# A change to a kernel

A Trainium2 kernel in Tile. Each change is traced through the code before it is run; then its result is given, and at the end why.

## The inputs

From the reference program:

~~~python
D_MODEL = 1024
BATCH = 1
SEQ = 1024
DEPTH = 1
N_META = 16
CHUNK = 128
RET_HEADS = 4
RET_DK = 128
RET_DV = 128
DSA_HEADS = 8
DSA_DH = 64
IDX_HEADS = 8
IDX_DH = 64
TOPK_MAX = 256
D_FF = 4 * D_MODEL
N_BUCKETS = 32
MAX_DISTANCE = 128
ROPE_BASE = 10000.0
EPS = 1e-6
NEG = -1e30
RET_W = RET_HEADS * RET_DV
DSA_W = DSA_HEADS * DSA_DH
D_MIX = RET_W + DSA_W
COL_SIZES = (RET_HEADS * RET_DK, RET_HEADS * RET_DK, RET_W, RET_W,
             DSA_W, DSA_DH, DSA_DH, IDX_HEADS * IDX_DH, IDX_DH, IDX_HEADS)
D_IN = sum(COL_SIZES)
SPLIT_POINTS = tuple(int(v) for v in np.cumsum(COL_SIZES)[:-1])
kernel_name = "hymba_retention_dsa_hybrid"
_drawn_inputs = setup_inputs
def setup_inputs(seed: int = 0) -> dict:
    key = jax.random.key(seed)
    ks = jax.random.split(key, 12)
    f32 = jnp.float32
    nrm = lambda k, s: jax.random.normal(k, s, dtype=f32)
    return {
        "x": nrm(ks[0], (BATCH, SEQ, D_MODEL)),
        "meta_tokens": nrm(ks[1], (N_META, D_MODEL)),
        "norm1_w": 1.0 + 0.02 * nrm(ks[2], (DEPTH, D_MODEL)),
        "w_in": nrm(ks[3], (DEPTH, D_MODEL, D_IN)) * D_MODEL ** -0.5,
        "ret_norm_w": 1.0 + 0.02 * nrm(ks[4], (DEPTH, RET_W)),
        "q_norm_w": 1.0 + 0.02 * nrm(ks[5], (DEPTH, DSA_DH)),
        "k_norm_w": 1.0 + 0.02 * nrm(ks[6], (DEPTH, DSA_DH)),
        "rel_bias": 0.5 * nrm(ks[7], (N_BUCKETS, DSA_HEADS)),
        "w_out": nrm(ks[8], (DEPTH, D_MIX, D_MODEL)) * D_MIX ** -0.5,
        "norm2_w": 1.0 + 0.02 * nrm(ks[9], (DEPTH, D_MODEL)),
        "w_ff1": nrm(ks[10], (DEPTH, D_MODEL, D_FF)) * D_MODEL ** -0.5,
        "w_ff2": nrm(ks[11], (DEPTH, D_FF, D_MODEL)) * D_FF ** -0.5,
    }
def setup_inputs(seed=0):
    import zlib
    import numpy as np
    out = dict(_drawn_inputs(seed))
    spreads = {}
    factors = {'norm1_w': 2.797, 'ret_norm_w': 6.895, 'q_norm_w': 8.0, 'k_norm_w': 8.0, 'norm2_w': 3.298}
    for name, (base, spread) in spreads.items():
        noise = np.random.default_rng([zlib.crc32(name.encode()), seed]).standard_normal(out[name].shape)
        drawn = base * np.exp(spread * noise) if base else spread * noise
        out[name] = __import__('jax').numpy.asarray(drawn.astype(out[name].dtype))
    for name, factor in factors.items():
        out[name] = (out[name] * factor).astype(out[name].dtype)
    return out
~~~

## The kernel

This version passes the check below. Parts that the changes do not touch are left out, as marked.

~~~python
from contextlib import ExitStack
import numpy as np
import concourse.bass as bass
import concourse.tile as tile
from concourse import mybir
from concourse._compat import with_exitstack
F32 = mybir.dt.float32
F32R = mybir.dt.float32r
BF = mybir.dt.bfloat16
I32 = mybir.dt.int32
AF = mybir.ActivationFunctionType
ALU = mybir.AluOpType
PSUM = bass.MemoryType.PSUM
DRAM = bass.MemoryType.DRAM
D = 1024
T = 1024
NM = 16
NB = 8
NK = NM + T
FF = 4096
NF = FF // 128
EPS = 1e-6
BIG = 1e30
TOPK = 256
RQ, RK, RV, RG, DQ, DK, DV, IQ, IK, IW = 0, 512, 1024, 1536, 2048, 2560, 2624, 2688, 3200, 3264
WIN = 272
WB = 9
SCRATCH = 1024
def shape_constants():
# ... lines 30 to 48 left out
    gam = [float(np.exp(lg[h] * 128)) for h in range(4)]
    L = WIN + 127
# ... lines 51 to 54 left out
    hot = np.zeros((32, L), np.float32)
    hot[bucket, np.arange(L)] = -1.0
    hot[31] += 1.0
    ident = np.eye(128, dtype=np.float32)
    pack = np.concatenate([a.reshape(128, -1) for a in (cos, sin, dec, vec)], axis=1)
    return ident, np.ascontiguousarray(pack), hot, gam
def chunks(n, c0=0):
    k = -(-n // 512)
    out = []
    for j in range(k):
        a, b = (n * j // k) // 2 * 2, (n * (j + 1) // k) // 2 * 2
        out.append((c0 + a, b - a))
    return out
@with_exitstack
def layer(ctx, tc, x, meta, norm1_w, w_in, ret_w, q_w, k_w, rel, w_out, norm2_w, w1, w2,
          ident_d, pack_d, hot_d, out, gam, dbg=None):
    nc = tc.nc
    dbg = dbg or (lambda name, ap: None)
    const = ctx.enter_context(tc.tile_pool(name="const", bufs=1))
    wp = ctx.enter_context(tc.tile_pool(name="wp", bufs=1))
    small = ctx.enter_context(tc.tile_pool(name="small", bufs=2))
    keep = ExitStack()
    kp_ = keep.enter_context(tc.tile_pool(name="keep", bufs=1, side="right"))
    stage = ExitStack()
    big = stage.enter_context(tc.tile_pool(name="p1", bufs=1))
    pp = ctx.enter_context(tc.tile_pool(name="pp", bufs=2, space=PSUM))
    dr = ctx.enter_context(tc.tile_pool(name="dr", bufs=1, space=DRAM))
    def psA():
        return pp.tile([128, 512], F32, tag="A", name="psA", bufs=3)
    def psB():
        return pp.tile([128, 512], F32, tag="R", name="psB", bufs=5)
    psC = psD = psB
    def page(name):
        return big.tile([128, 4, 512], F32R, tag="pg", name=name, bufs=8)
    nbuf = {"row": 3, "jk": 2}
    def row(name):
        return big.tile([128, NK], F32, tag="row", name=name, bufs=nbuf["row"])
    jk = {}
    def junk():
        return jk["act"]
    def junk_v():
        return jk["dve"]
    def bcast(src, n):
        return bass.AP(tensor=src.tensor, offset=src.offset, ap=[[0, 128], [1, n]])
    ident = const.tile([128, 128], F32, name="ident")
    nc.sync.dma_start(ident, ident_d)
    nrow = const.tile([128, D], F32, name="nrow", tag="nrow")
    nc.sync.dma_start(nrow, bcast(norm1_w, D))
    nhalf = const.tile([128, 9], F32, name="nhalf")
    nc.vector.memset(nhalf, -0.5)
    epst = {}
    for f in (1.0, 4.0, 64.0):
        epst[f] = const.tile([128, 9], F32, name=f"eps{int(f)}")
        nc.vector.memset(epst[f], EPS * f)
    def rsqrt(ms, k, f=1.0, P=128):
        y = small.tile([128, k], F32, name="rs_y", tag=f"rsy{k}", bufs=6)
        nc.gpsimd.tensor_tensor(y[:P], ms, epst[f][:P, :k], op=ALU.add)
        nc.gpsimd.tensor_tensor(y[:P], y[:P], nhalf[:P, :k], op=ALU.pow)
        return y
    def norm_T(src, P, dst):
        ss = small.tile([128, 1], F32, name="ss")
        nc.scalar.activation(junk()[:P, :D], src, AF.Square, scale=D ** -0.5, accum_out=ss[:P])
        r = rsqrt(ss[:P], 1, 1.0, P)
        u = row("u")
        nc.vector.scalar_tensor_tensor(u[:P, :D], src, r[:P], nrow[:P], op0=ALU.mult, op1=ALU.mult)
        for dg in range(2):
            tp = psB().rearrange("p (a b) -> p a b", a=4)
            for a in range(4):
                d = 4 * dg + a
                nc.tensor.transpose(tp[:, a, :P], u[:P, 128 * d:128 * d + 128], ident[:P, :P])
            hi, lo = dst(dg)
            nc.scalar.activation(hi, tp[:, :, :P], AF.Copy)
            nc.vector.tensor_tensor(lo, tp[:, :, :P], hi.bitcast(F32), op=ALU.subtract)
    ikh = big.tile([128, NK], F32R, name="ikh")
    ikl = big.tile([128, NK], F32R, name="ikl")
    iqt = [big.tile([128, 8, 128], F32R, name=f"iq{k}") for k in range(2)]
    for e in ("act", "dve", "top"):
        jk[e] = big.tile([128, NK], BF, name=f"jk_{e}")
    uth = [[page(f"uh{t}{g}") for g in range(2)] for t in range(2)]
    utl = [[page(f"ul{t}{g}") for g in range(2)] for t in range(2)]
    umh = const.tile([128, 8, NM], F32R, name="umh")
    uml = const.tile([128, 8, NM], F32R, name="uml")
    def load_x(b):
        xt = row("xt")
        nc.sync.dma_start(xt[:, :D], x[128 * b:128 * b + 128, :])
        return xt
    def split(raw, n, eng=None):
        hi = wp.tile([128, n], F32R, tag="wh", name="wh", bufs=WB)
        lo = wp.tile([128, n], F32R, tag="wl", name="wl", bufs=WB)
        shp = hi if len(raw.shape) == 2 else hi.rearrange("p (a b) -> p a b", a=raw.shape[1])
        shl = lo if len(raw.shape) == 2 else lo.rearrange("p (a b) -> p a b", a=raw.shape[1])
        nc.scalar.activation(shp, raw, AF.Copy)
        (eng or nc.gpsimd).tensor_tensor(shl, raw, shp.bitcast(F32), op=ALU.subtract)
        return hi, lo
    def load_cols(src, slices, d0=0, nd=8, eng=None):
        n = sum(w for _, w in slices)
        hs, ls = [], []
        for d in range(d0, d0 + nd, 2):
            raw = wp.tile([128, 2, n], F32, tag="wr", name="wr", bufs=3)
            w = slices[0][1]
            step = slices[1][0] - slices[0][0] if len(slices) > 1 else 0
            if len(slices) > 2:
                for j in range(2):
                    a = bass.AP(tensor=src.tensor, offset=src[128 * (d + j):, slices[0][0]:].offset,
                                ap=[[src.shape[1], 128], [step, len(slices)], [1, w]])
                    nc.sync.dma_start(raw[:, j].rearrange("p (s w) -> p s w", w=w), a)
            else:
                c = 0
                for s, w in slices:
                    nc.sync.dma_start(raw[:, :, c:c + w],
                                      src[128 * d:128 * d + 256, s:s + w].rearrange("(j p) w -> p j w", p=128))
                    c += w
            for j in range(2):
                h, l = split(raw[:, j], n, eng)
                hs.append(h)
                ls.append(l)
        return hs, ls
    def u_sl(b, d):
        if b == 8:
            return umh[:, d, :], uml[:, d, :]
        o = 128 * (b % 4)
        return uth[b // 4][d // 4][:, d % 4, o:o + 128], utl[b // 4][d // 4][:, d % 4, o:o + 128]
    def proj(ps, b, hs, ls, c0, n):
        P = NM if b == 8 else 128
        for d in range(8):
            uh, ul = u_sl(b, d)
            wh, wl = hs[d][:, c0:c0 + n], ls[d][:, c0:c0 + n]
            nc.tensor.matmul(ps[:P, :n], uh, wh, start=d == 0, stop=False)
            nc.tensor.matmul(ps[:P, :n], ul, wh, start=False, stop=False)
            nc.tensor.matmul(ps[:P, :n], uh, wl, start=False, stop=d == 7)
    def do_norm1(b):
        if b == 8:
            xm = row("xt")
            nc.sync.dma_start(xm[:NM, :D], meta)
            norm_T(xm[:NM, :D], NM, lambda g: (umh[:, 4 * g:4 * g + 4, :], uml[:, 4 * g:4 * g + 4, :]))
        else:
            o = 128 * (b % 4)
            xt = load_x(b)
            norm_T(xt[:, :D], 128, lambda g: (uth[b // 4][g][:, :, o:o + 128], utl[b // 4][g][:, :, o:o + 128]))
    NS = 200
    kn = kp_.tile([128, 9, 64], F32, name="kn")
    vv = kp_.tile([128, 9, 128], F32R, name="vv")
    absw = const.tile([128, NB, 8], F32, name="absw")
    sgnw = const.tile([128, NB, 8], F32, name="sgnw")
    w8 = const.tile([128, NB, 8], F32, name="w8")
    kss = const.tile([128, 9], F32, name="kss")
    nc.vector.memset(kss, 1.0)
    def small_proj(b, hs, ls):
        P = NM if b == 8 else 128
        ps = psA()
        proj(ps, b, hs, ls, 0, NS)
        s = big.tile([128, NS], F32, name="smp", tag="smp", bufs=3)
# ... lines 207 to 216 left out
        return s
    def stacks(tp, n, k0, hi, lo, sign):
        k = slice(k0, k0 + n)
        for a in (slice(0, 64), slice(64, 128)):
            nc.scalar.activation(hi[a, k], tp[0:64, :n], AF.Copy, scale=sign)
        for a in (slice(0, 64), slice(64, 128)):
            nc.vector.scalar_tensor_tensor(lo[a, k], tp[0:64, :n], sign, hi[0:64, k].bitcast(F32),
                                           op0=ALU.mult, op1=ALU.subtract)
    def key_T(srcs, k0, hi, lo, sign=1.0):
        tp = psB()
        n = 0
        for s, P in srcs:
            nc.tensor.transpose(tp[0:64, n:n + P], s, ident[:P, :P])
            n += P
        stacks(tp, n, k0, hi, lo, sign)
    ncol = [NM + 128 * (i + 1) for i in range(NB)]
    sc = [None] * NB
    def sc_tile(i, shape, dt, name):
        return kp_.tile(shape, dt, tag=f"sc{i}", name=name)
    def load_small():
        sh, sl = [], []
        lo8 = big.tile([128, 8, NS], F32R, tag="pk", name="wsl")
        for g in range(4):
            raw = wp.tile([128, 2, NS], F32, tag="wr", name="wrs", bufs=3)
            for c, w0, w in ((0, IK, 72), (72, DK, 128)):
                nc.sync.dma_start(raw[:, :, c:c + w], w_in[256 * g:256 * g + 256, w0:w0 + w].rearrange("(j p) w -> p j w", p=128))
            for j in range(2):
                hi = big.tile([128, NS], F32R, tag=("t1", "t2", "ro", "qkT")[g], name="wsh", bufs=2)
                lo = lo8[:, 2 * g + j]
                nc.scalar.activation(hi, raw[:, j], AF.Copy)
                nc.gpsimd.tensor_tensor(lo, raw[:, j], hi.bitcast(F32), op=ALU.subtract)
                sh.append(hi)
                sl.append(lo)
        return sh, sl
    def index_q(b):
        ps = psA()
        proj(ps, b, ih, il, 0, 512)
        nat = wp.tile([128, 512], F32, tag="rl", name="nat", bufs=2)
        nc.scalar.activation(nat, ps, AF.Copy, scale=0.125)
        tp = psB()
        for c in range(4):
            nc.tensor.transpose(tp[:, 128 * c:128 * c + 128], nat[:, 128 * c:128 * c + 128], ident)
        st = iqt[b % 2]
        t4 = tp.rearrange("p (c n) -> p c n", c=4)
        q4 = st.rearrange("p (c e) n -> p c e n", e=2)
        for e in range(2):
            a, z = (slice(0, 64), slice(64, 128)) if e == 0 else (slice(64, 128), slice(0, 64))
            nc.scalar.activation(q4[a, :, e], t4[a], AF.Copy)
            nc.vector.tensor_tensor(q4[z, :, e], t4[a], q4[a, :, e].bitcast(F32), op=ALU.subtract)
        return st
    def index(i, st):
        sc[i] = sc_tile(i, [128, ncol[i]], F32, "sc")
        for h in range(8):
            for c0, w in chunks(ncol[i]):
                dst = sc[i][:, c0:c0 + w]
                ps = psC()
                nc.tensor.matmul(ps[:, :w], st[:, h], ikh[:, c0:c0 + w], start=True, stop=False)
                nc.tensor.matmul(ps[:, :w], st[:, h], ikl[:, c0:c0 + w], start=False, stop=True)
                r = big.tile([128, 512], F32, tag="oh", name="rl", bufs=3)
                nc.scalar.activation(r[:, :w], ps[:, :w], AF.Relu, scale=absw[:, i, h:h + 1])
                if h == 0:
                    nc.vector.tensor_scalar(dst, r[:, :w], sgnw[:, i, h:h + 1], None, op0=ALU.mult)
                else:
                    nc.vector.scalar_tensor_tensor(dst, r[:, :w], sgnw[:, i, h:h + 1], dst, op0=ALU.mult, op1=ALU.add)
        diag = sc[i][:, ncol[i] - 128:]
        nc.gpsimd.affine_select(diag, diag, pattern=[[-1, 128]], compare_op=ALU.is_ge, fill=-BIG,
                                base=0, channel_multiplier=1)
    do_norm1(0)
    sh, sl = load_small()
    do_norm1(1)
    do_norm1(8)
    ih, il = load_cols(w_in, [(IQ, 512)])
    s8 = small_proj(8, sh, sl)
    key_T([(s8[:NM, 0:64], NM)], 0, ikh, ikl)
    for b in range(NB):
        if b + 2 < NB:
            do_norm1(b + 2)
        sb = small_proj(b, sh, sl)
        key_T([(sb[:, 0:64], 128)], NM + 128 * b, ikh, ikl)
        if b:
            index(b, index_q(b))
    sc[0] = sc_tile(0, [128, ncol[0]], F32, "sc")
    pk = big.tile([128, pack_d.shape[1]], F32, name="pk", tag="pk")
    nc.sync.dma_start(pk, pack_d)
    cosT = pk[:, 0:576].rearrange("p (b c) -> p b c", b=9)
    sinT = pk[:, 576:1152].rearrange("p (b c) -> p b c", b=9)
    decT = pk[:, 1152:1664].rearrange("p (h c) -> p h c", h=4)
    vecs = pk[:, 1664:1676].rearrange("p (k h) -> p k h", k=3)
    kgain = const.tile([128, 64], F32, name="kgain")
    nc.sync.dma_start(kgain, bcast(k_w, 64))
    qgain = const.tile([128, 64], F32, name="qgain")
    nc.sync.dma_start(qgain, bcast(q_w, 64))
    rgain = big.tile([128, 512], F32, name="rgain")
    nc.sync.dma_start(rgain, bcast(ret_w, 512))
    dbg("sc7", sc[7])
    yrd = dr.tile([128, NB, 512], F32, name="yrd")
    qd = dr.tile([128, NB, 512], F32, name="qd")
    def rotate(ps, P, b, nqk, name):
        src = ps[:P, 0:128 * nqk].rearrange("p (q s c) -> p q s c", q=nqk, s=2)
        t1 = big.tile([128, 2, 2, 64], F32, name="t1", tag="t1", bufs=2)
        t2 = big.tile([128, 2, 2, 64], F32, name="t2", tag="t2", bufs=2)
        nc.vector.tensor_tensor(t1[:P, :nqk], src, cosT[:P, b, None, None, :].to_broadcast([P, nqk, 2, 64]), op=ALU.mult)
        nc.vector.tensor_tensor(t2[:P, :nqk], src, sinT[:P, b, None, None, :].to_broadcast([P, nqk, 2, 64]), op=ALU.mult)
        ro = big.tile([128, 2, 2, 64], F32, name="ro", tag="ro", bufs=2)
        nc.gpsimd.tensor_tensor(ro[:P, :nqk, 0], t1[:P, :nqk, 0], t2[:P, :nqk, 1], op=ALU.subtract)
        nc.gpsimd.tensor_tensor(ro[:P, :nqk, 1], t1[:P, :nqk, 1], t2[:P, :nqk, 0], op=ALU.add)
        return ro.rearrange("p q s c -> p q (s c)")
    for h in range(4):
        hs, ls = load_cols(w_in, [(RQ + 128 * h, 128), (RK + 128 * h, 128), (RV + 128 * h, 128), (RG + 128 * h, 128)])
        ps = psA()
        proj(ps, 8, hs, ls, 128, 256)
        km = rotate(ps, NM, 8, 1, "km")
        vm = big.tile([128, 128], F32, name="vm", tag="vz", bufs=2)
        nc.scalar.activation(vm[:NM], ps[:NM, 128:256], AF.Copy, scale=vecs[:NM, 2, h:h + 1])
        pd = psD()
        nc.tensor.matmul(pd[:, 0:128], km[:NM, 0], vm[:NM], start=True, stop=True)
        S = big.tile([128, 128], F32, name="S", tag="S", bufs=2)
        nc.scalar.activation(S, pd[:, 0:128], AF.Copy)
        for t in range(2):
            ssr = small.tile([128, 4], F32, name="ssr")
            oh = big.tile([128, 4, 128], F32, name="oh", tag="oh", bufs=3)
            fg = big.tile([128, 4, 128], F32, name="fg", tag="fg", bufs=2)
            for q in range(4):
                c = 4 * t + q
                ps = psA()
                proj(ps, c, hs, ls, 0, 512)
                ro = rotate(ps, 128, c, 2, "ro")
                vz = big.tile([128, 128], F32, name="vz", tag="vz", bufs=2)
                nc.scalar.activation(vz, ps[:, 256:384], AF.Copy, scale=vecs[:, 1, h:h + 1])
                th = big.tile([128, 128], F32, name="th", tag="th", bufs=2)
                nc.scalar.activation(th, ps[:, 384:512], AF.Tanh, scale=0.5)
                gs = big.tile([128, 128], F32, name="gs", tag="gs", bufs=2)
                nc.vector.tensor_tensor(gs, ps[:, 384:512], rgain[:, 128 * h:128 * h + 128], op=ALU.mult)
                nc.vector.scalar_tensor_tensor(fg[:, q], th, 1.0, gs, op0=ALU.add, op1=ALU.mult)
                tp = psB()
                nc.tensor.transpose(tp[:, 0:128], ro[:, 0], ident)
                nc.tensor.transpose(tp[:, 128:256], ro[:, 1], ident)
                qkT = big.tile([128, 256], F32, name="qkT", tag="qkT", bufs=2)
                nc.scalar.activation(qkT, tp[:, 0:256], AF.Copy)
                p1 = psD()
                nc.tensor.matmul(p1[:, 0:128], qkT[:, 128:256], qkT[:, 0:128], start=True, stop=True)
                if c < 7:
                    nc.tensor.matmul(p1[:, 128:256], ro[:, 1], vz, start=True, stop=True)
                sm = big.tile([128, 128], F32, name="sm", tag="sm", bufs=2)
                nc.vector.tensor_tensor(sm, p1[:, 0:128], decT[:, h], op=ALU.mult)
                p2 = psD()
                nc.tensor.matmul(p2[:, 0:128], sm, vz, start=True, stop=False)
                nc.tensor.matmul(p2[:, 0:128], qkT[:, 0:128], S, start=False, stop=True)
                if c < 7:
                    Sn = big.tile([128, 128], F32, name="S", tag="S", bufs=2)
                    nc.vector.scalar_tensor_tensor(Sn, S, gam[h], p1[:, 128:256], op0=ALU.mult, op1=ALU.add)
                    S = Sn
                nc.scalar.activation(oh[:, q], p2[:, 0:128], AF.Copy, scale=vecs[:, 0, h:h + 1])
                nc.scalar.activation(junk()[:, :128], oh[:, q], AF.Square, scale=2.0 * 128.0 ** -0.5, accum_out=ssr[:, q:q + 1])
            r = rsqrt(ssr, 4, 4.0)
            for q in range(4):
                nc.vector.scalar_tensor_tensor(oh[:, q], oh[:, q], r[:, q:q + 1], fg[:, q], op0=ALU.mult, op1=ALU.mult)
            nc.sync.dma_start(yrd[:, 4 * t:4 * t + 4, 128 * h:128 * h + 128], oh)
            dbg(f"yr{h}{t}", oh.rearrange("p a b -> p (a b)"))
    hs, ls = load_cols(w_in, [(DQ, 512)])
    for b in range(NB):
        ps = psA()
        proj(ps, b, hs, ls, 0, 512)
        p3 = ps.rearrange("p (h c) -> p h c", h=8)
        sq = wp.tile([128, 8, 64], F32, tag="rl", name="sq", bufs=2)
        nc.scalar.activation(sq, p3, AF.Square)
        ssq = small.tile([128, 8], F32, name="ssq")
        nc.vector.tensor_reduce(ssq, sq, axis=mybir.AxisListType.X, op=ALU.add)
        r = rsqrt(ssq, 8, 64.0)
        qn = wp.tile([128, 8, 64], F32, tag="rl", name="qn", bufs=2)
        nc.vector.tensor_tensor(qn, p3, r[:, :, None].to_broadcast([128, 8, 64]), op=ALU.mult)
        nc.gpsimd.tensor_tensor(qn, qn, qgain[:, None, :].to_broadcast([128, 8, 64]), op=ALU.mult)
        nc.sync.dma_start(qd[:, b], qn.rearrange("p a b -> p (a b)"))
    def count_ge(g, cand, cnt):
        for j, i in enumerate(g):
            nc.vector.tensor_scalar(junk_v()[:, :ncol[i]], sc[i], cand[:, j:j + 1], 0.0, op0=ALU.is_ge, op1=ALU.add,
                                    accum_out=cnt[:, j:j + 1])
    def count_sign(g, cand, cnt):
        for j, i in enumerate(g):
            nc.scalar.activation(jk["top"][:, :ncol[i]], sc[i], AF.Sign, scale=-1.0, bias=cand[:, j:j + 1],
                                 accum_out=cnt[:, j:j + 1])
    def topk(g, on_act):
        k = len(g)
        def st(name, dt, bufs=2):
            return small.tile([128, k], dt, name=name, tag=f"{name}{g[0]}", bufs=bufs)
        zero = st("tz", F32, 1)
        nc.vector.memset(zero, 0.0)
        cnt = st("tcnt", F32)
        count_ge(g, zero, cnt)
        t0 = st("tt", I32)
# ... lines 407 to 441 left out
        for j, i in enumerate(g):
            n = ncol[i]
            Tj = thr[:, j:j + 1]
            need = small.tile([128, 1], F32, name="need")
            nc.vector.tensor_scalar(junk_v()[:, :n], sc[i], Tj, 0.0, op0=ALU.is_gt, op1=ALU.add, accum_out=need)
            nc.vector.tensor_scalar(need, need, -1.0, float(TOPK), op0=ALU.mult, op1=ALU.add)
            eq = big.tile([128, NK], BF, tag="eq", name="eq", bufs=1)
# ... lines 449 to 455 left out
            nc.gpsimd.affine_select(diag, diag, pattern=[[-1, 128]], compare_op=ALU.is_ge, fill=BIG,
                                    base=0, channel_multiplier=1)
    runs = [topk([6, 7], True), topk([1, 2, 3, 4, 5], False)]
    while runs:
        for g in list(runs):
            try:
                next(g)
            except StopIteration:
                runs.remove(g)
    nc.gpsimd.memset(sc[0], 0.0)
    nc.gpsimd.affine_select(sc[0][:, NM:], sc[0][:, NM:], pattern=[[-1, 128]], compare_op=ALU.is_ge, fill=BIG,
                            base=0, channel_multiplier=1)
    dbg("mk7", sc[7])
    dbg("mk1", sc[1])
    stage.close()
    up = ctx.enter_context(tc.tile_pool(name="up", bufs=1))
    knh = up.tile([128, NK], F32R, name="knh")
    knl = up.tile([128, NK], F32R, name="knl")
    bias = up.tile([128, 8, WIN], F32, name="bias")
    u2h = [[up.tile([128, 4, 512], F32R, name=f"vh0{g}") for g in range(2)], None]
    u2l = [[up.tile([128, 4, 512], F32R, name=f"vl0{g}") for g in range(2)], None]
    big = stage.enter_context(tc.tile_pool(name="p2", bufs=1))
    nbuf.update(row=8)
    jk["act"] = big.tile([128, D], BF, name="jk_act2")
    kr = rsqrt(kss, 9)
    for b in range(9):
        P = NM if b == 8 else 128
        nc.vector.scalar_tensor_tensor(kn[:P, b], kn[:P, b], kr[:P, b:b + 1], kgain[:P], op0=ALU.mult, op1=ALU.mult)
    key_T([(kn[:NM, 8], NM)], 0, knh, knl, -1.0)
    for t in range(2):
        key_T([(kn[:, b], 128) for b in range(4 * t, 4 * t + 4)], NM + 512 * t, knh, knl, -1.0)
    L = hot_d.shape[1]
    hot = big.tile([32, L], F32, tag="hp", name="hot", bufs=2)
    nc.sync.dma_start(hot, hot_d)
    relt = big.tile([32, 8], F32, name="relt")
    nc.sync.dma_start(relt, rel)
    gd = dr.tile([128, 8, L], F32, name="gd")
    for h in range(8):
        ps = psB()
        nc.tensor.matmul(ps[:, :L], relt[:, h:h + 1].to_broadcast([32, 128]), hot, start=True, stop=True)
        gt = row("gt")
        nc.scalar.activation(gt[:, :L], ps[:, :L], AF.Copy)
        nc.sync.dma_start(gd[:, h], gt[:, :L])
    gap = gd[:]
    nc.sync.dma_start(bias, bass.AP(tensor=gap.tensor, offset=gap.offset + 127, ap=[[8 * L - 1, 128], [L, 8], [1, WIN]]))
    dbg("bias", bias.rearrange("p a b -> p (a b)"))
    ydsa = {}
    segs = {}
    for i in range(NB):
        n = ncol[i]
        win = min(n, WIN)
        segs[i] = [(c0, w, False) for c0, w in chunks(n - win)] + [(n - win, win, True)]
    qst = {}
    def load_q(i):
        qr = wp.tile([128, 512], F32, tag="rl", name="qr", bufs=2)
        nc.sync.dma_start(qr, qd[:, i])
        tp = psB()
        for c in range(4):
            nc.tensor.transpose(tp[:, 128 * c:128 * c + 128], qr[:, 128 * c:128 * c + 128], ident)
        qst[i] = big.tile([128, 8, 128], F32R, tag="qs", name="qs", bufs=2)
        t4 = tp.rearrange("p (c n) -> p c n", c=4)
        q4 = qst[i].rearrange("p (c e) n -> p c e n", e=2)
        for e in range(2):
            a, z = (slice(0, 64), slice(64, 128)) if e == 0 else (slice(64, 128), slice(0, 64))
            nc.scalar.activation(q4[a, :, e], t4[a], AF.Copy)
            nc.vector.tensor_tensor(q4[z, :, e], t4[a], q4[a, :, e].bitcast(F32), op=ALU.subtract)
    def attend_p(i, g):
        n = ncol[i]
        win = min(n, WIN)
        mb = big.tile([128, 4, WIN], F32, tag="mb", name="mb", bufs=2)
        nc.gpsimd.tensor_tensor(mb[:, :, :win], bias[:, 4 * g:4 * g + 4, WIN - win:],
                                sc[i][:, None, n - win:].to_broadcast([128, 4, win]), op=ALU.add)
        P = []
        sums = small.tile([128, 4], F32, name="sums")
        rs = small.tile([128, 4], F32, name="rs")
        for hh in range(4):
            p = row("P")
            mn = small.tile([128, len(segs[i])], F32, name="mn", tag=f"mn{len(segs[i])}")
            for k, (c0, w, last) in enumerate(segs[i]):
                ps = psC()
                nc.tensor.matmul(ps[:, :w], qst[i][:, 4 * g + hh, :], knh[:, c0:c0 + w], start=True, stop=False)
                nc.tensor.matmul(ps[:, :w], qst[i][:, 4 * g + hh, :], knl[:, c0:c0 + w], start=False, stop=True)
                nc.vector.tensor_tensor_reduce(
                    out=p[:, c0:c0 + w], in0=ps[:, :w], in1=mb[:, hh, :win] if last else sc[i][:, c0:c0 + w],
                    scale=1.0, scalar=3e38, op0=ALU.add, op1=ALU.min, accum_out=mn[:, k:k + 1])
            m1 = mn
            if len(segs[i]) > 1:
                m1 = small.tile([128, 1], F32, name="m1")
                nc.vector.tensor_reduce(m1, mn, axis=mybir.AxisListType.X, op=ALU.min)
            nc.scalar.activation(p[:, :n], p[:, :n], AF.Exp, scale=-1.0, bias=m1, accum_out=sums[:, hh:hh + 1])
            nc.vector.reciprocal(rs[:, hh:hh + 1], sums[:, hh:hh + 1])
            nc.gpsimd.tensor_tensor(p[:, :n], p[:, :n], rs[:, hh:hh + 1].to_broadcast([128, n]), op=ALU.mult)
            P.append(p)
        return P
    def attend_v(i, g, P):
        if g == 0:
            ydsa[i] = big.tile([128, 4, 128], F32, tag="yd", name="yd", bufs=4)
        y = ydsa[i]
        pv = psD()
        tiles = [(8, 0, NM)] + [(b, NM + 128 * b, 128) for b in range(i + 1)]
        for k, (b, k0, kp) in enumerate(tiles):
            tp = psB()
            for hh in range(4):
                nc.tensor.transpose(tp[:kp, 128 * hh:128 * hh + 128], P[hh][:, k0:k0 + kp], ident)
            ph = big.tile([128, 512], F32R, tag="ph", name="ph", bufs=2)
            pl = big.tile([128, 512], F32R, tag="pl", name="pl", bufs=2)
            nc.scalar.activation(ph[:kp], tp[:kp], AF.Copy)
            nc.vector.tensor_tensor(pl[:kp], tp[:kp], ph[:kp].bitcast(F32), op=ALU.subtract)
            nc.tensor.matmul(pv, vv[:kp, b, :], ph[:kp], start=k == 0, stop=False)
            nc.tensor.matmul(pv, vv[:kp, b, :], pl[:kp], start=False, stop=k == len(tiles) - 1)
        p4 = pv.rearrange("p (c e n) -> p c e n", c=2, e=2)
        tmp = small.tile([128, 2, 128], F32, name="ytmp", tag="ytmp", bufs=2)
        for e in range(2):
            a, z = (slice(0, 64), slice(64, 128)) if e == 0 else (slice(64, 128), slice(0, 64))
            nc.scalar.activation(tmp[a], p4[z, :, e], AF.Copy)
            nc.vector.tensor_tensor(y[a, 2 * g:2 * g + 2], p4[a, :, e], tmp[a], op=ALU.add)
        if g == 1:
            dbg(f"yd{i}", y.rearrange("p a b -> p (a b)"))
    nrow = const.tile([128, D], F32, name="nrow2", tag="nrow")
    nc.sync.dma_start(nrow, bcast(norm2_w, D))
    hd = dr.tile([128, NB, D], F32, name="hd")
    ow = {}
    def out_piece(t, ch, b):
        if b == 4 * t:
            ow[0] = load_cols(w_out, [(512 * ch, 512)])
        hs, ls = ow[0]
        yr = wp.tile([128, 512], F32, tag="rl", name="yr", bufs=2)
        nc.sync.dma_start(yr, yrd[:, b])
        hp = big.tile([128, 512], F32, tag="hp", name="hp", bufs=2)
        nc.sync.dma_start(hp, x[128 * b:128 * b + 128, 512 * ch:512 * ch + 512])
        tp = psB()
        for c in range(4):
            nc.tensor.transpose(tp[:, 128 * c:128 * c + 128], yr[:, 128 * c:128 * c + 128], ident)
        ps = psA()
        for k, src in enumerate((tp.rearrange("p (c n) -> p c n", c=4), ydsa[b])):
            yh = big.tile([128, 4, 128], F32R, tag="yh", name="yh", bufs=3)
            yl = big.tile([128, 4, 128], F32R, tag="yl", name="yl", bufs=3)
            nc.scalar.activation(yh, src, AF.Copy)
            nc.vector.tensor_tensor(yl, src, yh.bitcast(F32), op=ALU.subtract)
            for c in range(4):
                d = 4 * k + c
                nc.tensor.matmul(ps, yh[:, c], hs[d], start=d == 0, stop=False)
                nc.tensor.matmul(ps, yl[:, c], hs[d], start=False, stop=False)
                nc.tensor.matmul(ps, yh[:, c], ls[d], start=False, stop=d == 7)
        nc.vector.tensor_tensor(hp, ps, hp, op=ALU.add)
        nc.sync.dma_start(hd[:, b, 512 * ch:512 * ch + 512], hp)
    def norm2_a(b):
        hr = row("hr")
        nc.sync.dma_start(hr[:, :D], hd[:, b])
        norm2(b, hr[:, :D])
    def norm2(b, src):
        s = slice(128 * (b % 4), 128 * (b % 4) + 128)
        norm_T(src, 128, lambda g: (u2h[b // 4][g][:, :, s], u2l[b // 4][g][:, :, s]))
    units = [(i, g) for i in range(NB) for g in range(2)]
    load_q(0)
    prev = None
    for i, g in units:
        if g == 0 and i + 1 < NB:
            load_q(i + 1)
        P = attend_p(i, g)
        if prev:
            attend_v(*prev)
        prev = (i, g, P)
        if i >= 4:
            k = 2 * (i - 4) + g
            out_piece(0, k // 4, k % 4)
    attend_v(*prev)
    for b in range(4):
        norm2_a(b)
# ... lines 625 to 628 left out
    big = ctx.enter_context(tc.tile_pool(name="p3", bufs=1))
    nbuf.update(row=2)
    hbuf = {k: [big.tile([128, T], F32R, name=f"{k}{j}") for j in range(4)] for k in ("hh", "hl")}
    hcnt = [0]
    u2h[1] = [big.tile([128, 4, 512], F32R, name=f"vh1{g}") for g in range(2)]
    u2l[1] = [big.tile([128, 4, 512], F32R, name=f"vl1{g}") for g in range(2)]
    acc = big.tile([128, NB, D], F32, name="acc")
    jk["act"] = big.tile([128, D], BF, name="jk_act3")
    for b in range(NB):
        nc.sync.dma_start(acc[:, b], hd[:, b])
        dbg(f"h{b}", acc[:, b])
        if b >= 4:
            norm2(b, acc[:, b])
    G = 2
    def ff1(g):
        res = []
        hl = {}
        for dg in range(2):
            raw = wp.tile([128, 4, 128 * G], F32, tag="wr", name="wr1", bufs=3)
# ... lines 648 to 650 left out
        for f in range(G):
            hh, hl_ = hbuf["hh"][hcnt[0] % 4], hbuf["hl"][hcnt[0] % 4]
            hcnt[0] += 1
            for t in range(2):
# ... lines 655 to 663 left out
                r = wp.tile([128, 512], F32, tag="rl", name="rf", bufs=2)
                nc.scalar.activation(r, ps, AF.Relu)
                sq = big.tile([128, 512], F32, tag="sqf", name="sqf", bufs=2)
# ... lines 667 to 671 left out
    def ff2(g, hid):
        ws = []
        for f in range(G):
            raw = wp.tile([128, D], F32, tag="wr", name="wr2", bufs=3)
# ... lines 676 to 697 left out
_INS = ["x", "meta_tokens", "norm1_w", "w_in", "ret_norm_w", "q_norm_w", "k_norm_w", "rel_bias", "w_out",
        "norm2_w", "w_ff1", "w_ff2"]
def build(nc, inputs, dbg=None):
    arrays, args = {}, []
    def add(name, a):
        arrays[name] = a
        args.append(nc.dram_tensor(name, a.shape, mybir.dt.from_np(a.dtype), kind="ExternalInput").ap())
# ... lines 705 to 709 left out
    ident, pack, hot, gam = shape_constants()
# ... lines 711 to 713 left out
    args.append(nc.dram_tensor("out_0_dram", (T, D), F32, kind="ExternalOutput").ap())
# ... lines 715 to 717 left out
def kernel(**inputs):
    import concourse.bacc as _bacc
    from concourse.bass_utils import run_bass_kernel_spmd as _run
    nc = _bacc.Bacc("TRN2", target_bir_lowering=False, num_devices=1, dynamic_dma_scratch_size=SCRATCH)
    arrays = build(nc, inputs)
    r = _run(nc, [arrays], core_ids=[0])
    return r.results[0]["out_0_dram"].reshape(1, T, D)
~~~

## The check

Each version is built for the chip and then run in the instruction-level simulator with its race detector on. The run must end, and the outputs must be finite and agree with the reference within bounds. A version can fail by a data race, a semaphore race, a deadlock, NaN or inf, wrong values, a read of memory that it has not written, or a refusal by the build. The simulator fills memory that was never written with NaN and refuses most reads of bytes that still belong to an earlier tile. Tile gives a tile its slot at its first write; tiles of one tag take their slots in the order in which the code first writes them, while other ready work may be reordered; a deadlock over slots is found when the kernel is built. The race detector takes semaphore waits and drains, with what follows from them, as order. Queue order serves between TensorE's matmuls and transposes, except in the row-tile case below; on another engine it does not order a compute instruction's write after an earlier compute instruction's read, whatever the distance. It also counts as data races, when nothing orders them, two engines on one PSUM bank and 32-partition quadrant, reads included; two matmuls from different row tiles of one tiling mode into one bank and quadrant; and two Pool instructions in which different Q7 cores both read or both write the same 16 partitions, the cores being counted from each operand's start partition. A wait on an engine's compute instruction covers its earlier compute instructions. Most reads of SBUF or PSUM bytes last written under another tensor's name are refused, padding included.

## Change 1, to the kernel above

~~~diff
--- before.py
+++ after.py
@@ -127,15 +127,19 @@
             nc.vector.tensor_tensor(lo, tp[:, :, :P], hi.bitcast(F32), op=ALU.subtract)
     ikh = big.tile([128, NK], F32R, name="ikh")
     ikl = big.tile([128, NK], F32R, name="ikl")
-    iqt = [big.tile([128, 8, 128], F32R, name=f"iq{k}") for k in range(2)]
+    xin = {}
+    for b in (1, 2):
+        xin[b] = big.tile([128, D], F32, tag="iq", name="xt", bufs=2)
+    uth = [[page(f"uh{t}{g}") for g in range(2)] for t in range(2)]
+    utl = [[page(f"ul{t}{g}") for g in range(2)] for t in range(2)]
     for e in ("act", "dve", "top"):
         jk[e] = big.tile([128, NK], BF, name=f"jk_{e}")
-    uth = [[page(f"uh{t}{g}") for g in range(2)] for t in range(2)]
-    utl = [[page(f"ul{t}{g}") for g in range(2)] for t in range(2)]
     umh = const.tile([128, 8, NM], F32R, name="umh")
     uml = const.tile([128, 8, NM], F32R, name="uml")
     def load_x(b):
-        xt = row("xt")
+        xt = xin.get(b)
+        if xt is None:
+            xt = row("xt")
         nc.sync.dma_start(xt[:, :D], x[128 * b:128 * b + 128, :])
         return xt
     def split(raw, n, eng=None):
@@ -256,7 +260,7 @@
         tp = psB()
         for c in range(4):
             nc.tensor.transpose(tp[:, 128 * c:128 * c + 128], nat[:, 128 * c:128 * c + 128], ident)
-        st = iqt[b % 2]
+        st = big.tile([128, 8, 128], F32R, tag="iq", name="iq", bufs=2)
         t4 = tp.rearrange("p (c n) -> p c n", c=4)
         q4 = st.rearrange("p (c e) n -> p c e n", e=2)
         for e in range(2):
@@ -282,6 +286,18 @@
         nc.gpsimd.affine_select(diag, diag, pattern=[[-1, 128]], compare_op=ALU.is_ge, fill=-BIG,
                                 base=0, channel_multiplier=1)
     do_norm1(0)
+    L = hot_d.shape[1]
+    hot = wp.tile([32, L], F32, tag="rl", name="hot", bufs=2)
+    nc.sync.dma_start(hot, hot_d)
+    relt = const.tile([32, 8], F32, name="relt")
+    nc.sync.dma_start(relt, rel)
+    gd = dr.tile([128, 8, L], F32, name="gd")
+    for h in range(8):
+        ps = psB()
+        nc.tensor.matmul(ps[:, :L], relt[:, h:h + 1].to_broadcast([32, 128]), hot, start=True, stop=True)
+        gt = wp.tile([128, 512], F32, tag="rl", name="gt", bufs=2)
+        nc.scalar.activation(gt[:, :L], ps[:, :L], AF.Copy)
+        nc.sync.dma_start(gd[:, h], gt[:, :L])
     sh, sl = load_small()
     do_norm1(1)
     do_norm1(8)
@@ -321,8 +337,9 @@
         nc.gpsimd.tensor_tensor(ro[:P, :nqk, 0], t1[:P, :nqk, 0], t2[:P, :nqk, 1], op=ALU.subtract)
         nc.gpsimd.tensor_tensor(ro[:P, :nqk, 1], t1[:P, :nqk, 1], t2[:P, :nqk, 0], op=ALU.add)
         return ro.rearrange("p q s c -> p q (s c)")
-    for h in range(4):
-        hs, ls = load_cols(w_in, [(RQ + 128 * h, 128), (RK + 128 * h, 128), (RV + 128 * h, 128), (RG + 128 * h, 128)])
+    st = {}
+    def ret_meta(h):
+        hs, ls = st["w", h]
         ps = psA()
         proj(ps, 8, hs, ls, 128, 256)
         km = rotate(ps, NM, 8, 1, "km")
@@ -332,47 +349,64 @@
         nc.tensor.matmul(pd[:, 0:128], km[:NM, 0], vm[:NM], start=True, stop=True)
         S = big.tile([128, 128], F32, name="S", tag="S", bufs=2)
         nc.scalar.activation(S, pd[:, 0:128], AF.Copy)
-        for t in range(2):
-            ssr = small.tile([128, 4], F32, name="ssr")
-            oh = big.tile([128, 4, 128], F32, name="oh", tag="oh", bufs=3)
-            fg = big.tile([128, 4, 128], F32, name="fg", tag="fg", bufs=2)
-            for q in range(4):
-                c = 4 * t + q
-                ps = psA()
-                proj(ps, c, hs, ls, 0, 512)
-                ro = rotate(ps, 128, c, 2, "ro")
-                vz = big.tile([128, 128], F32, name="vz", tag="vz", bufs=2)
-                nc.scalar.activation(vz, ps[:, 256:384], AF.Copy, scale=vecs[:, 1, h:h + 1])
-                th = big.tile([128, 128], F32, name="th", tag="th", bufs=2)
-                nc.scalar.activation(th, ps[:, 384:512], AF.Tanh, scale=0.5)
-                gs = big.tile([128, 128], F32, name="gs", tag="gs", bufs=2)
-                nc.vector.tensor_tensor(gs, ps[:, 384:512], rgain[:, 128 * h:128 * h + 128], op=ALU.mult)
-                nc.vector.scalar_tensor_tensor(fg[:, q], th, 1.0, gs, op0=ALU.add, op1=ALU.mult)
-                tp = psB()
-                nc.tensor.transpose(tp[:, 0:128], ro[:, 0], ident)
-                nc.tensor.transpose(tp[:, 128:256], ro[:, 1], ident)
-                qkT = big.tile([128, 256], F32, name="qkT", tag="qkT", bufs=2)
-                nc.scalar.activation(qkT, tp[:, 0:256], AF.Copy)
-                p1 = psD()
-                nc.tensor.matmul(p1[:, 0:128], qkT[:, 128:256], qkT[:, 0:128], start=True, stop=True)
-                if c < 7:
-                    nc.tensor.matmul(p1[:, 128:256], ro[:, 1], vz, start=True, stop=True)
-                sm = big.tile([128, 128], F32, name="sm", tag="sm", bufs=2)
-                nc.vector.tensor_tensor(sm, p1[:, 0:128], decT[:, h], op=ALU.mult)
-                p2 = psD()
-                nc.tensor.matmul(p2[:, 0:128], sm, vz, start=True, stop=False)
-                nc.tensor.matmul(p2[:, 0:128], qkT[:, 0:128], S, start=False, stop=True)
-                if c < 7:
-                    Sn = big.tile([128, 128], F32, name="S", tag="S", bufs=2)
-                    nc.vector.scalar_tensor_tensor(Sn, S, gam[h], p1[:, 128:256], op0=ALU.mult, op1=ALU.add)
-                    S = Sn
-                nc.scalar.activation(oh[:, q], p2[:, 0:128], AF.Copy, scale=vecs[:, 0, h:h + 1])
-                nc.scalar.activation(junk()[:, :128], oh[:, q], AF.Square, scale=2.0 * 128.0 ** -0.5, accum_out=ssr[:, q:q + 1])
+        st["S", h] = S
+    def ret_in(h, c):
+        hs, ls = st["w", h]
+        q = c % 4
+        if q == 0:
+            st["ss", h] = small.tile([128, 4], F32, name="ssr")
+            st["oh", h] = big.tile([128, 4, 128], F32, name="oh", tag="oh", bufs=3)
+            st["fg", h] = big.tile([128, 4, 128], F32, name="fg", tag="fg", bufs=2)
+        ps = psA()
+        proj(ps, c, hs, ls, 0, 512)
+        ro = rotate(ps, 128, c, 2, "ro")
+        vz = big.tile([128, 128], F32, name="vz", tag="vz", bufs=2)
+        nc.scalar.activation(vz, ps[:, 256:384], AF.Copy, scale=vecs[:, 1, h:h + 1])
+        th = big.tile([128, 128], F32, name="th", tag="th", bufs=2)
+        nc.scalar.activation(th, ps[:, 384:512], AF.Tanh, scale=0.5)
+        gs = big.tile([128, 128], F32, name="gs", tag="gs", bufs=2)
+        nc.vector.tensor_tensor(gs, ps[:, 384:512], rgain[:, 128 * h:128 * h + 128], op=ALU.mult)
+        nc.vector.scalar_tensor_tensor(st["fg", h][:, q], th, 1.0, gs, op0=ALU.add, op1=ALU.mult)
+        return h, c, ro, vz, st["ss", h], st["oh", h], st["fg", h]
+    def ret_out(h, c, ro, vz, ssr, oh, fg):
+        q = c % 4
+        S = st["S", h]
+        tp = psB()
+        nc.tensor.transpose(tp[:, 0:128], ro[:, 0], ident)
+        nc.tensor.transpose(tp[:, 128:256], ro[:, 1], ident)
+        qkT = big.tile([128, 256], F32, name="qkT", tag="qkT", bufs=2)
+        nc.scalar.activation(qkT, tp[:, 0:256], AF.Copy)
+        p1 = psD()
+        nc.tensor.matmul(p1[:, 0:128], qkT[:, 128:256], qkT[:, 0:128], start=True, stop=True)
+        if c < 7:
+            nc.tensor.matmul(p1[:, 128:256], ro[:, 1], vz, start=True, stop=True)
+        sm = big.tile([128, 128], F32, name="sm", tag="sm", bufs=2)
+        nc.vector.tensor_tensor(sm, p1[:, 0:128], decT[:, h], op=ALU.mult)
+        p2 = psD()
+        nc.tensor.matmul(p2[:, 0:128], qkT[:, 0:128], S, start=True, stop=False)
+        nc.tensor.matmul(p2[:, 0:128], sm, vz, start=False, stop=True)
+        if c < 7:
+            Sn = big.tile([128, 128], F32, name="S", tag="S", bufs=2)
+            nc.vector.scalar_tensor_tensor(Sn, S, gam[h], p1[:, 128:256], op0=ALU.mult, op1=ALU.add)
+            st["S", h] = Sn
+        nc.scalar.activation(oh[:, q], p2[:, 0:128], AF.Copy, scale=vecs[:, 0, h:h + 1])
+        nc.scalar.activation(junk()[:, :128], oh[:, q], AF.Square, scale=2.0 * 128.0 ** -0.5, accum_out=ssr[:, q:q + 1])
+        if q == 3:
             r = rsqrt(ssr, 4, 4.0)
-            for q in range(4):
-                nc.vector.scalar_tensor_tensor(oh[:, q], oh[:, q], r[:, q:q + 1], fg[:, q], op0=ALU.mult, op1=ALU.mult)
-            nc.sync.dma_start(yrd[:, 4 * t:4 * t + 4, 128 * h:128 * h + 128], oh)
-            dbg(f"yr{h}{t}", oh.rearrange("p a b -> p (a b)"))
+            for j in range(4):
+                nc.vector.scalar_tensor_tensor(oh[:, j], oh[:, j], r[:, j:j + 1], fg[:, j], op0=ALU.mult, op1=ALU.mult)
+            nc.sync.dma_start(yrd[:, c - 3:c + 1, 128 * h:128 * h + 128], oh)
+            dbg(f"yr{h}{c // 4}", oh.rearrange("p a b -> p (a b)"))
+    prev = None
+    for h in range(4):
+        st["w", h] = load_cols(w_in, [(o + 128 * h, 128) for o in (RQ, RK, RV, RG)])
+        ret_meta(h)
+        for c in range(NB):
+            cur = ret_in(h, c)
+            if prev:
+                ret_out(*prev)
+            prev = cur
+    ret_out(*prev)
     hs, ls = load_cols(w_in, [(DQ, 512)])
     for b in range(NB):
         ps = psA()
@@ -484,26 +518,15 @@
     key_T([(kn[:NM, 8], NM)], 0, knh, knl, -1.0)
     for t in range(2):
         key_T([(kn[:, b], 128) for b in range(4 * t, 4 * t + 4)], NM + 512 * t, knh, knl, -1.0)
-    L = hot_d.shape[1]
-    hot = big.tile([32, L], F32, tag="hp", name="hot", bufs=2)
-    nc.sync.dma_start(hot, hot_d)
-    relt = big.tile([32, 8], F32, name="relt")
-    nc.sync.dma_start(relt, rel)
-    gd = dr.tile([128, 8, L], F32, name="gd")
-    for h in range(8):
-        ps = psB()
-        nc.tensor.matmul(ps[:, :L], relt[:, h:h + 1].to_broadcast([32, 128]), hot, start=True, stop=True)
-        gt = row("gt")
-        nc.scalar.activation(gt[:, :L], ps[:, :L], AF.Copy)
-        nc.sync.dma_start(gd[:, h], gt[:, :L])
     gap = gd[:]
     nc.sync.dma_start(bias, bass.AP(tensor=gap.tensor, offset=gap.offset + 127, ap=[[8 * L - 1, 128], [L, 8], [1, WIN]]))
     dbg("bias", bias.rearrange("p a b -> p (a b)"))
     ydsa = {}
     segs = {}
+    wins = {i: min(ncol[i], WIN if i < 2 else 240) for i in range(NB)}
     for i in range(NB):
         n = ncol[i]
-        win = min(n, WIN)
+        win = wins[i]
         segs[i] = [(c0, w, False) for c0, w in chunks(n - win)] + [(n - win, win, True)]
     qst = {}
     def load_q(i):
@@ -521,7 +544,7 @@
             nc.vector.tensor_tensor(q4[z, :, e], t4[a], q4[a, :, e].bitcast(F32), op=ALU.subtract)
     def attend_p(i, g):
         n = ncol[i]
-        win = min(n, WIN)
+        win = wins[i]
         mb = big.tile([128, 4, WIN], F32, tag="mb", name="mb", bufs=2)
         nc.gpsimd.tensor_tensor(mb[:, :, :win], bias[:, 4 * g:4 * g + 4, WIN - win:],
                                 sc[i][:, None, n - win:].to_broadcast([128, 4, win]), op=ALU.add)
@@ -543,13 +566,12 @@
                 m1 = small.tile([128, 1], F32, name="m1")
                 nc.vector.tensor_reduce(m1, mn, axis=mybir.AxisListType.X, op=ALU.min)
             nc.scalar.activation(p[:, :n], p[:, :n], AF.Exp, scale=-1.0, bias=m1, accum_out=sums[:, hh:hh + 1])
-            nc.vector.reciprocal(rs[:, hh:hh + 1], sums[:, hh:hh + 1])
-            nc.gpsimd.tensor_tensor(p[:, :n], p[:, :n], rs[:, hh:hh + 1].to_broadcast([128, n]), op=ALU.mult)
             P.append(p)
-        return P
-    def attend_v(i, g, P):
+        nc.vector.reciprocal(rs, sums)
+        return P, rs
+    def attend_v(i, g, P, rs):
         if g == 0:
-            ydsa[i] = big.tile([128, 4, 128], F32, tag="yd", name="yd", bufs=4)
+            ydsa[i] = big.tile([128, 4, 128], F32, tag="yd", name="yd", bufs=6)
         y = ydsa[i]
         pv = psD()
         tiles = [(8, 0, NM)] + [(b, NM + 128 * b, 128) for b in range(i + 1)]
@@ -563,12 +585,17 @@
             nc.vector.tensor_tensor(pl[:kp], tp[:kp], ph[:kp].bitcast(F32), op=ALU.subtract)
             nc.tensor.matmul(pv, vv[:kp, b, :], ph[:kp], start=k == 0, stop=False)
             nc.tensor.matmul(pv, vv[:kp, b, :], pl[:kp], start=False, stop=k == len(tiles) - 1)
+        rb = psB()
+        for hh in range(4):
+            nc.tensor.transpose(rb[:, 128 * hh:128 * hh + 128], rs[:, hh:hh + 1].to_broadcast([128, 128]), ident)
+        r4 = rb.rearrange("p (c e n) -> p c e n", c=2, e=2)
         p4 = pv.rearrange("p (c e n) -> p c e n", c=2, e=2)
         tmp = small.tile([128, 2, 128], F32, name="ytmp", tag="ytmp", bufs=2)
         for e in range(2):
             a, z = (slice(0, 64), slice(64, 128)) if e == 0 else (slice(64, 128), slice(0, 64))
             nc.scalar.activation(tmp[a], p4[z, :, e], AF.Copy)
-            nc.vector.tensor_tensor(y[a, 2 * g:2 * g + 2], p4[a, :, e], tmp[a], op=ALU.add)
+            nc.vector.tensor_tensor(tmp[a], p4[a, :, e], tmp[a], op=ALU.add)
+            nc.vector.tensor_tensor(y[a, 2 * g:2 * g + 2], r4[a, :, e], tmp[a], op=ALU.mult)
         if g == 1:
             dbg(f"yd{i}", y.rearrange("p a b -> p (a b)"))
     nrow = const.tile([128, D], F32, name="nrow2", tag="nrow")
@@ -588,8 +615,8 @@
             nc.tensor.transpose(tp[:, 128 * c:128 * c + 128], yr[:, 128 * c:128 * c + 128], ident)
         ps = psA()
         for k, src in enumerate((tp.rearrange("p (c n) -> p c n", c=4), ydsa[b])):
-            yh = big.tile([128, 4, 128], F32R, tag="yh", name="yh", bufs=3)
-            yl = big.tile([128, 4, 128], F32R, tag="yl", name="yl", bufs=3)
+            yh = big.tile([128, 4, 128], F32R, tag="yh", name="yh", bufs=2)
+            yl = big.tile([128, 4, 128], F32R, tag="yl", name="yl", bufs=2)
             nc.scalar.activation(yh, src, AF.Copy)
             nc.vector.tensor_tensor(yl, src, yh.bitcast(F32), op=ALU.subtract)
             for c in range(4):
@@ -612,10 +639,10 @@
     for i, g in units:
         if g == 0 and i + 1 < NB:
             load_q(i + 1)
-        P = attend_p(i, g)
+        P, rs = attend_p(i, g)
         if prev:
             attend_v(*prev)
-        prev = (i, g, P)
+        prev = (i, g, P, rs)
         if i >= 4:
             k = 2 * (i - 4) + g
             out_piece(0, k // 4, k % 4)
~~~

### Trace

1. Hunks in order.
 - (a) `iqt` is dropped. `xin[1]`, `xin[2]` join tag "iq" (bufs=2, 4096 B each). `uth`/`utl` are declared before `jk`. `load_x` uses `xin`.
 - (b) `index_q` takes a fresh "iq" tile per call.
 - (c) The `hot`/`relt`/`gd` block moves to just after `do_norm1(0)`. It uses wp tag "rl" (bufs=2), const and psB.
 - (d) Retention is split into `ret_meta`, `ret_in` and `ret_out`, pipelined by one chunk across heads. The two `p2` matmuls swap order.
 - (e) `wins` gives 240 columns for i >= 2.
 - (f) The softmax division leaves `attend_p` and becomes a PE broadcast `rb` (psB) with a multiply in `attend_v`.
 - (g) "yd" goes from 4 to 6 bufs, "yh" and "yl" from 3 to 2, and `prev` carries `rs`.

2. Tag "iq". Both kinds of tile hold 4096 B per partition. First writes run: `xin[1]` in `do_norm1(1)`, `xin[2]` at b=0 (`do_norm1(b + 2)`), then iq(1) at b=1, iq(2) at b=2, up to iq(7). iq(1) takes the slot of `xin[1]`, whose last reader is `norm_T`, earlier in the code. iq(3) follows the matmuls of `index(1)`. Does each iq cover its bytes before `st[:, h]` is read? For e=0, `q4[a, :, e]` writes partitions 0-63 and `q4[z, :, e]` writes 64-127 of the even heads; e=1 does the odd heads. All eight are written, so no byte of x is read under the new name. `xin` is read as `xt[:, :D]`, fully loaded by its DMA.

3. Tag "rl" in hunk (c). `hot` lives through eight matmuls while eight `gt` tiles pass through the same two-slot tag. Would slots handed out in strict rotation lock up, gt(1) waiting for `hot` while matmul 6 waits for a PSUM slot? The passing `attend_v` decides it: `pv` holds one of five "R" slots while up to nine `tp` tiles, plus `ps` tiles, cycle through the rest. Strict rotation would already block there, so a tile takes any freed slot. gt(0) uses the other slot, its DMA frees it, and gt(1) follows. After h=7 both are free for `nat`.

4. Operands of (c). L = 272 + 127 = 399, so `ps[:, :L]` is 1596 B, within one bank, and `gt[:, :L]` fits 512 columns. `hot` is [32, 399] and `relt` [32, 8]; both are filled by DMA before the first matmul. `gd` receives all eight rows, and the bias DMA names the same `gap.tensor`, so Tile orders it as a dependency. `L` remains in scope there. const grows by the tiny `relt` and p2 loses it; a full space total cannot be formed from the printed lines.

5. Names in (d). `st = {}` sits in `layer`; `index_q` and `topk` define their own local `st`, so neither shadows the dict for `ret_in`. At c=4, `st["ss", h]`, `st["oh", h]` and `st["fg", h]` are replaced before `ret_out(h, 3)` runs. Does chunk 3 then use the wrong group? No: `ret_in` returned the old objects in its tuple. `c - 3:c + 1` gives 0:4 at c=3 and 4:8 at c=7.

6. Slots in (d), at the head boundary. After `ret_in(0,7)` and `ret_out(0,6)` the live tiles of tags "ro", "vz" and "S" are ro(7), vz(7) and S7. `load_cols` for head 1 needs eight of nine "wh" slots, and every `proj` of head 0 precedes it. `ret_meta(1)` puts km in the second "ro" slot, vm in the second "vz" slot, and S in the slot of S6, which `ret_out(0,6)` last read. Then `ret_in(1,0)` takes the km and vm slots, released by the `pd` matmul. `ret_out(0,7)` frees the old ones and writes no Sn. In mid-head, ret_in(c+1) needs the slot of chunk c-1, freed by ret_out(c-1). "fg": fg(h, t=1) at c=4 takes the slot of fg(h-1, 1), finished by `ret_out(h-1, 7)`. `ssr` has two slots and at most two live; `oh` has three. No wait points forward.

7. The `p2` swap: `qkT` with `S` carries start=True, `sm` with `vz` carries stop=True. Both write columns 0:128 of a bank owned by `p2`. The sum is unchanged.

8. Window of 240. `bias[p, c]` reads index 127 - p + c, so its distance is 144 + p - c; offset `WIN - win` = 32 starts it at column n-240. The nearest dropped column, n-241, is 113 from row p=0. With 32 buckets and range 128 a causal log bucket at 113 is 16 + floor(16·ln(113/16)/ln 8) = 16 + floor(15.04) = 31, and at 112 it is 16 + floor(14.97) = 30. Bucket 31 is the one cancelled by `hot[31] += 1.0`, so dropped columns have zero bias. The bucket lines are among those left out of `shape_constants`; the formula is the usual one for these constants.

9. Segments. i=2: n=400, chunks(160) is one piece. i=5: 544 gives two of 272. i=7: 800 gives two of 400. i=1: n - win = 0, chunks is empty, win = 272. All are at most 512, and the `mn` tag sizes stay 1 to 3 columns.

10. Deferred division. `Exp` is shifted by `m1`, so P lies in 0..1 and each sum is at least about 1. `nc.vector.reciprocal(rs, sums)` runs after four accumulator columns are written. `rs` has two slots: unit u's is read in `attend_v` after `attend_p(u+1)`, and u+2 needs the first only after that.

11. `rb`. The transpose of `rs[:, hh:hh + 1].to_broadcast([128, 128])` gives out[m, n] = rs[n] on every partition. `pv` columns are hh·128 + query, with hh = 2c + e, and `r4` uses the same split, so the scale meets its own query and head. Is a step of 0 legal as PE input? The kernel already feeds `relt[...].to_broadcast([32, 128])` as a stationary operand, and out = in.T @ identity puts `rs` in that position. The Trainium skill's PSUM page states that four transposes packed in one bank are fine, since nothing accumulates.

12. The tail on DVE: `tmp[a] = p4[a] + tmp[a]`, then `y = r4[a] * tmp[a]`. Each has one PSUM input; the Trainium skill's PSUM page allows VectorE at most one tensor input from there. Each also has one SBUF input, so the two-quadrant hang has no first instruction here. The same-engine read after write of `tmp` is a tracked dependency that Tile gives a wait. `rb` is its own bank.

13. Slots in (g). yd(4) and yd(5) fill slots five and six. yd(6) is written in unit (6,1), and ydsa[0] has its last reader in `out_piece(0, 1, 0)` at (6,0). yd(7) at (7,1) follows the piece at (6,1) for ydsa[1]. `yh`/`yl` need two each per piece. In bytes, 2 × 2048 more for yd against 2 × 2048 less cancels. Removing the Pool multiply leaves `mb` adds starting at partition 0, with cores on their own partitions.

14. Weighing. No fault stands. The riskiest new access is the broadcast transpose into `rb`, closed by the column layout shared by `p4` and `r4`; next is the 240 window, closed by bucket 31 starting at 113. The forecast is that the version passes, with some doubt left for the unseen bucket lines.

Verdict before the run: it passes the check (chance of passing: 88 in 100).

### Result

The version passed the check.

## Why change 1 passed

A near version deadlocked:

~~~text
DeadlockException: Deadlock detected!
Tile yd_6028 (needed by I-6104, InstTensorTensor from kernel.py::598) is waiting for a slot of tag 'yd' (without tag= or offset=, a tile's tag is its name) of pool 'p2' (bufs=4); all of that tag's slots are held by yd_5072, yd_5221, yd_5440, yd_5681.
Tile ytmp_6517 (needed by I-6518, InstActivation from kernel.py::596) is waiting for a slot of tag 'ytmp' (without tag= or offset=, a tile's tag is its name) of pool 'small' (bufs=2); all of that tag's slots are held by ytmp_6101, ytmp_6309.
[cut]
~~~

From that version to this one:

~~~diff
--- before.py
+++ after.py
@@ -572,5 +572,5 @@
     def attend_v(i, g, P, rs):
         if g == 0:
-            ydsa[i] = big.tile([128, 4, 128], F32, tag="yd", name="yd", bufs=4)
+            ydsa[i] = big.tile([128, 4, 128], F32, tag="yd", name="yd", bufs=6)
         y = ydsa[i]
         pv = psD()
@@ -616,6 +616,6 @@
         ps = psA()
         for k, src in enumerate((tp.rearrange("p (c n) -> p c n", c=4), ydsa[b])):
-            yh = big.tile([128, 4, 128], F32R, tag="yh", name="yh", bufs=3)
-            yl = big.tile([128, 4, 128], F32R, tag="yl", name="yl", bufs=3)
+            yh = big.tile([128, 4, 128], F32R, tag="yh", name="yh", bufs=2)
+            yl = big.tile([128, 4, 128], F32R, tag="yl", name="yl", bufs=2)
             nc.scalar.activation(yh, src, AF.Copy)
             nc.vector.tensor_tensor(yl, src, yh.bitcast(F32), op=ALU.subtract)
~~~

The weakest place is tag "yd". yd(4) is first written in `attend_v(4, 0, ...)`, in unit (4,1), while `ydsa[0]` is last read by `out_piece(0, 1, 0)`, in unit (6,0). With `bufs=6`, yd(4) and yd(5) take free slots, yd(6) comes in unit (6,1) after that read, and yd(7) in (7,1) after the read of `ydsa[1]` in (6,1). No yd waits on later code.

With `bufs=4` the near version needs that later piece pulled ahead. Its message shows yd_6028 waiting with four yd tiles held, and a third ytmp waiting behind two held ones. Likely the blocked multiplies keep `rb` of (4,0) and (4,1), unit (5,0) keeps `pv` and `rb`, and `pv` of (5,1) takes the fifth "R" slot. The piece's `tp` then gets none. The cut message does not print tag "R".

The earlier kernel also had four yd slots. Without `rb`, its blocked units likely held four `pv`, and the fifth "R" slot let the piece run early. The rule, tiles of one tag first written in code order while other ready work may move, comes from the check's statement; the held yd and ytmp slots come from the message, and the held "R" slots are inferred.

On a chip. No chip run of this version is shown, and a pass in the simulator leaves that open.

The trace in hindsight. The forecast was right. Step 13 decided it: it placed yd(4) and yd(5) in "slots five and six" and found the last read of `ydsa[0]` at (6,0), before yd(6) at (6,1). The trace did not ask what `rb` adds to the five "R" slots when `y` cannot be written, which is likely why four yd slots no longer suffice; whether five would do is not shown. Step 14 named the broadcast transpose as riskiest, while the near run points to yd. The result settles the doubt on the 240 window within the check's bounds; step 8 rested on left-out bucket lines and the usual formula. It also settles the unsummed space.

To carry over. When a change adds a PSUM tile that stays held until a write into a slot-limited tile, compare that tile's first write in code order with the last read of the slot it needs, and count the PSUM slots left for that read to run early.
